# A change to a kernel

A Trainium2 kernel in raw Bass. Each change is traced through the code before it is run; then its result is given, and at the end why.

## The inputs

From the reference program:

~~~python
D_MODEL = 1024
BATCH = 1
SEQ = 256
DEPTH = 2
N_MIXERS = 2
RMS_EPS = 1e-6
FFN_HIDDEN = 2816
Q_BLOCK = 128
NEG = -1e30
MLA_HEADS = 16
MLA_Q_LORA = 384
MLA_KV_LORA = 256
MLA_NOPE = 64
MLA_ROPE = 32
MLA_V = 64
ROPE_THETA = 10000.0
NSA_HEADS = 16
NSA_GROUPS = 4
NSA_QK = 64
NSA_V = 64
CMP_BLOCK = 32
CMP_STRIDE = 16
CMP_HIDDEN = 128
SEL_BLOCK = 64
SEL_TOP_N = 16
WINDOW = 512
SEL_Q_CHUNK = 16
REL_BUCKETS = 32
REL_MAX_DIST = 128
DEPTH_2 = 1
MEM_LEN = 256
DA_HEADS = 8
DA_HEAD_DIM = 64
DA_QK = DA_HEADS * 2 * DA_HEAD_DIM
DA_V = DA_HEADS * 2 * DA_HEAD_DIM
SSD_EXPAND = 2
SSD_INNER = SSD_EXPAND * D_MODEL
SSD_HEAD_DIM = 64
SSD_HEADS = SSD_INNER // SSD_HEAD_DIM
SSD_GROUPS = 4
SSD_HEADS_PER_GROUP = SSD_HEADS // SSD_GROUPS
SSD_STATE = 128
SSD_CONV = 4
SSD_CHUNK = 128
SSD_CONV_DIM = SSD_INNER + 2 * SSD_GROUPS * SSD_STATE
XA_HEADS = 4
XA_HEAD_DIM = D_MODEL // XA_HEADS
D_FF = 2816
N_BRANCH = 2
NORM_EPS = 1e-6
SUBLN_EPS = 1e-5
_drawn_inputs = setup_inputs
def setup_inputs(seed=0):
    out = dict(first_inputs(seed))
    for name, value in second_inputs(seed + 1).items():
        if name != "x":
            out[name + "_2"] = value
    return out
def setup_inputs(seed=0):
    import zlib
    import numpy as np
    out = dict(_drawn_inputs(seed))
    spreads = {}
    factors = {'ffn_norm_a': 6.445,
     'mix_norm': 7.461,
     'ffn_norm_b': 7.504,
     'final_norm': 4.202,
     'mla_q_norm': 8.0,
     'mla_kv_norm': 8.0,
     'nsa_cmp_pos_k': 8.0,
     'ffn1_pre_g_2': 3.624,
     'ffn1_post_g_2': 5.114,
     'mix_pre_g_2': 2.88,
     'mix_post_g_2': 3.973,
     'b_gate_2': 8.0,
     'da_lambda_q1_2': 5.272,
     'da_lambda_k1_2': 8.0,
     'da_subln_g_2': 6.957,
     'ssd_conv_b_2': 3.891,
     'ssd_norm_g_2': 5.429,
     'xa_pre_g_2': 5.122,
     'xa_post_g_2': 20.623,
     'mem_norm_g_2': 3.28,
     'ffn2_pre_g_2': 31.783,
     'ffn2_post_g_2': 50.424,
     'nsa_cmp_pos_v': 4.361,
     'ssd_D_2': 8.0}
    for name, (base, spread) in spreads.items():
        noise = np.random.default_rng([zlib.crc32(name.encode()), seed]).standard_normal(out[name].shape)
        drawn = base * np.exp(spread * noise) if base else spread * noise
        out[name] = __import__('jax').numpy.asarray(drawn.astype(out[name].dtype))
    for name, factor in factors.items():
        out[name] = (out[name] * factor).astype(out[name].dtype)
    return out
~~~

## The kernel

This version passes the check below. Parts that the changes do not touch are left out, as marked.

~~~python
from contextlib import ExitStack, contextmanager
import numpy as np
import concourse.bass as bass
from concourse import mybir
F32 = mybir.dt.float32
F32R = mybir.dt.float32r
ACT = mybir.ActivationFunctionType
ALU = mybir.AluOpType
AX = mybir.AxisListType
P = 128
T = 256
D = 1024
DC = D // P
FF = 2816
FC = FF // P
HEADS = 16
# ... lines 17 to 21 left out
MLA_Q, MLA_KV, MLA_NOPE, MLA_ROPE, MLA_V = 384, 256, 64, 32, 64
NSA_GROUPS, CMP_BLOCK, CMP_STRIDE = 4, 32, 16
N_CMP = (T - CMP_BLOCK) // CMP_STRIDE + 1
# ... lines 25 to 27 left out
DA_HEADS = 8
SSD_HEADS, SSD_GROUPS, SSD_INNER = 32, 4, 2048
SSD_P = SSD_INNER // SSD_HEADS
SC = SSD_INNER // P
XBC = (SSD_INNER + 2 * SSD_GROUPS * P) // P
CONV = 4
XA_HEADS = 4
LAM_INIT = 0.8 - 0.6
NSA_QK, DA_QK, XA_HEAD_DIM = 64, 64, D // XA_HEADS
# ... lines 37 to 50 left out
    at = 0
# ... lines 52 to 61 left out
CONSTS = {}
def const_layout():
    at = 0
    for name, n in (("ident", P), ("ones", P), ("tri", P), ("mask", T), ("cos", T), ("sin", T), ("valid", 2 * N_CMP),
                    ("bucket", TOEP)):
        CONSTS[name] = (at, n)
        at += n
    return at
N_CONST = const_layout()
# ... lines 71 to 73 left out
        at, n = CONSTS[name]
# ... lines 75 to 83 left out
    row = p % half
# ... lines 85 to 123 left out
    turned = lambda w: np.concatenate([w[..., half:], w[..., :half]], axis=-1)
# ... lines 125 to 147 left out
    q, k, v, z, xbc, dt, gate = np.split(w, np.cumsum([D, D, D, SSD_INNER, XBC * P, SSD_HEADS]), axis=1)
# ... lines 149 to 165 left out
    vec = {
        "ffn_a0": cols(x["ffn_norm_a"][0]), "ffn_a1": cols(x["ffn_norm_a"][1]),
        "mix0": cols(x["mix_norm"][0]), "mix1": cols(x["mix_norm"][1]),
        "ffn_b0": cols(x["ffn_norm_b"][0]), "ffn_b1": cols(x["ffn_norm_b"][1]),
        "final": cols(x["final_norm"]), "cq": cols(x["mla_q_norm"]), "ckv": cols(x["mla_kv_norm"]),
        "pos_k": cols(x["nsa_cmp_pos_k"]), "pos_v": cols(x["nsa_cmp_pos_v"]),
# ... lines 172 to 183 left out
        at, n = VECS[name]
        vecs[:, at:at + n] = v
    at = VECS["lam"][0]
# ... lines 187 to 195 left out
class Steps:
    def __init__(self, sem):
        self.sem, self.n = sem, 0
    def step(self, engine, instruction):
        self.n += 1
        instruction.then_inc(self.sem, 1)
        engine.wait_ge(self.sem, self.n)
class Ring:
    def __init__(self, nc, ctx, w):
        def tiles(name, dt, n):
            return [ctx.enter_context(nc.sbuf_tensor(f"{name}{s}", [P, SLOT_TILES * P], dt)) for s in range(n)]
        self.raw, self.hi, self.lo = tiles("w_raw", F32, RAW), tiles("w_hi", F32R, CUT), tiles("w_lo", F32R, CUT)
        self.loaded = [ctx.enter_context(nc.semaphore(f"w_loaded{s}")) for s in range(RAW)]
        self.hi_done, self.lo_done, self.mm_done = (
            ctx.enter_context(nc.semaphore(n)) for n in ("w_hi_done", "w_lo_done", "mm_done"))
        self.source, self.first, self.chunk0, self.end, chunks = [], {}, {}, [], 0
# ... lines 212 to 252 left out
    def part(self, n, at, cols=P):
        return self.hi[n % CUT][:, at:at + cols], self.lo[n % CUT][:, at:at + cols]
def product(pe, out, still, moving, start, stop):
    pe.matmul(out, still[0], moving[0], start=start, stop=False)
    pe.matmul(out, still[0], moving[1], start=False, stop=False)
    return pe.matmul(out, still[1], moving[0], start=False, stop=stop)
class Pair:
    def __init__(self, hi, lo):
        self.hi, self.lo = hi, lo
    def at(self, c, t=slice(0, T)):
        return self.hi[:, c, t], self.lo[:, c, t]
def emit(nc, w, out, stop=None):
    root = ExitStack()
    uid = [0]
    in_use = []
    with root:
        def make(ctx):
            def sb(name, shape, dt=F32):
                uid[0] += 1
                return ctx.enter_context(nc.sbuf_tensor(f"{name}_{uid[0]}", shape, dt))
            return sb
        @contextmanager
        def scope():
            with ExitStack() as c:
                yield make(c)
        def semaphores(*names):
            uid[0] += 1
            new = [nc.alloc_semaphore(name=f"{n}_{uid[0]}") for n in names]
            in_use.extend(new)
            return new
# ... lines 283 to 286 left out
        def block():
            return nc.Block(no_gpsimd_drain=True)
# ... lines 289 to 291 left out
        pair = lambda s, name, n: Pair(s(name + "_hi", [P, n, T], F32R), s(name + "_lo", [P, n, T], F32R))
        h = sb("residual", [P, DC, T])
        xn = pair(sb, "x", DC)
# ... lines 295 to 300 left out
        consts = sb("consts", [P, N_CONST])
        eps_t = sb("eps", [P, 2])
        EPS = {1e-6: eps_t[:, 0:1], 1e-5: eps_t[:, 1:2]}
        bank = [root.enter_context(nc.psum_tensor(f"bank{i}", [P, 512], F32)) for i in range(8)]
# ... lines 305 to 307 left out
        def vec(name, i=0, n=1):
            at, _ = VECS[name]
            return vecs[:, at + i:at + i + n]
        ident, tri = const("ident"), const("tri")
        ones = sb("ones", [P, P])[:, :]
        consts_in = root.enter_context(nc.semaphore("consts_in"))
        class Tail:
            def __init__(self, gain=None, dst=None, total=h_sum, offset=0, squares=sq):
                self.gain, self.dst, self.total, self.offset, self.sq = gain, dst, total, offset, squares
                self.given, self.hi, self.added = semaphores("given", "tail_hi", "added")
            def act(self, act, m, src):
                act.wait_ge(self.given, m + 1)
                if m >= 2:
                    act.wait_ge(self.added, m - 1)
                last = act.activation(self.sq[:, m % 2, :], src, ACT.Square)
                if self.gain:
                    last = act.activation(self.dst.hi[:, m + self.offset, :], src, ACT.Copy, scale=self.gain(m))
                last.then_inc(self.hi, 1)
# ... lines 326 to 336 left out
        class Inverse:
            def __init__(self, n, eps=1e-6, total=h_sum, out=inv, tok=None, b=7):
                self.n, self.eps, self.total, self.out, self.tok, self.bank = n, eps, total, out, tok, bank[b]
                self.root = root_t
                self.summed, self.rooted, self.inverted = semaphores("summed", "rooted", "inverted")
            def pe(self, pe):
                last = pe.matmul(self.bank[:, 0:T], ones, self.total[:, :], start=True, stop=True)
                if self.tok is not None:
                    for t in range(2):
                        last = pe.matmul(self.bank[:, T + t:T + t + 1], self.total[:, t * P:(t + 1) * P], ones[:, 0:1],
                                         start=True, stop=True)
                last.then_inc(self.summed, 1)
            def act(self, act, used=None):
                act.wait_ge(self.summed, 1)
                if used:
                    act.wait_ge(used, 1)
                n = T if self.tok is None else T + 2
                act.activation(self.root[:, 0:n], self.bank[:, 0:n], ACT.Sqrt, bias=EPS[self.eps],
                               scale=1.0 / self.n).then_inc(self.rooted, 1)
            def dve(self, dve):
                dve.wait_ge(self.rooted, 1)
                last = dve.reciprocal(self.out[:, :], self.root[:, 0:T])
                if self.tok is not None:
                    last = dve.reciprocal(self.tok[:, :], self.root[:, T:T + 2])
                last.then_inc(self.inverted, 1)
                dve.wait_ge(self.inverted, 1)
        class Part:
            def __init__(self, name, kind, x, k, chunks, cols=T):
                self.name, self.kind, self.x, self.k, self.chunks, self.cols = name, kind, x, k, chunks, cols
# ... lines 366 to 389 left out
        def project(parts, leave, inverses=(), post=None, later=None, tail=None, tail_src=None, sp_first=None,
                    pe_first=None, act_first=None, pool=None, between=None):
            pe_at, act_at, dve_at = between or ({}, {}, {})
            chunks = [(p, j) for p in parts for j in range(p.chunks)]
            c0 = ring.chunk0[parts[0].name]
            ends = {ring.end[n] - c0 - 1: n for n in range(ring.blocks)}
            left, posted, step_d = semaphores("left", "posted", "step")
# ... lines 397 to 399 left out
            with block() as b:
                @b.sync
                def _(sp):
                    if sp_first:
                        sp_first(sp)
                    for n in range(first_n + RAW, last_n + RAW + 1):
                        ring.load(sp, n)
                if pool:
                    @b.gpsimd
                    def _(eng):
                        pool(eng)
                @b.tensor
                def _(pe):
# ... lines 413 to 416 left out
                    for i, (p, j) in enumerate(chunks):
                        if i >= 4:
                            pe.wait_ge(left, i - 3)
# ... lines 420 to 423 left out
                def _(act):
# ... lines 425 to 429 left out
                    for i in range(len(chunks)):
# ... lines 431 to 434 left out
                            t.act(act, m, tail_src(i))
                        if i == len(chunks) - 1:
                            ring.left_hi = ends[i] + CUT
                        elif i in ends:
                            ring.cut_hi(act, ends[i] + CUT)
                        for work in act_at.get(i, ()):
                            work(act)
# ... lines 442 to 448 stand in the diff
                    for i, (p, j) in enumerate(chunks):
                        dve.wait_ge(mm_done, c0 + i + 1)
                        last = leave(dve, steps, i, p.view(bank[i % 4]), posted)
                        if i in tails:
                            t, m = tails[i]
                            last.then_inc(t.given, 1)
                            dve.wait_ge(t.given, m + 1)
                            dve.sem_inc(left, 1)
                        else:
                            last.then_inc(left, 1)
# ... lines 459 to 474 left out
        def ffn(name, y=None, next_gain=None):
            gu0, dn0 = ring.first[name + "_gu"], ring.first[name + "_dn"]
            gu_c, dn_c = ring.chunk0[name + "_gu"], ring.chunk0[name + "_dn"]
            scaled, silu_done, prod_done, hid_hi, hid_lo, out_done = semaphores(
                "scaled", "silu_done", "prod_done", "hid_hi", "hid_lo", "out_done")
            one = Inverse(D)
            dst = h if y is None else y
# ... lines 482 to 486 left out
            with scope() as s:
# ... lines 488 to 492 left out
                with block() as b:
# ... lines 494 to 571 left out
                    def _(dve):
# ... lines 573 to 578 left out
                        def scale(i, j):
                            dve.wait_ge(mm_done, i + (gu_c + 1))
                            dve.tensor_tensor(gur[:, j, :].rearrange("p (a t) -> p a t", a=2),
                                              bank[j][:, :].rearrange("p (a t) -> p a t", a=2), twice,
                                              ALU.mult).then_inc(scaled, 1)
# ... lines 584 to 613 left out
                        for m in range(DC):
# ... lines 615 to 617 left out
                            if y is None:
                                dve.scalar_tensor_tensor(out=h[:, m, :], in0=o, scalar=0.5, in1=h[:, m, :],
                                                         op0=ALU.mult, op1=ALU.add).then_inc(tail.given, 1)
# ... lines 621 to 628 left out
        def add_normed(y, gain, factor, next_gain, n=D):
            one = Inverse(n)
            tail = Tail(next_gain, xn) if next_gain else None
            normed, out_ready, stored = semaphores("normed", "out_ready", "stored")
            given = tail.given if tail else out_ready
            with block() as b:
                @b.tensor
                def _(pe):
                    one.pe(pe)
                @b.scalar
                def _(act):
                    one.act(act)
                    for c in range(DC):
                        if tail:
                            tail.act(act, c, h[:, c, :])
                @b.vector
                def _(dve):
                    one.dve(dve)
                    def add(c):
                        dve.wait_ge(normed, c + 1)
                        dve.scalar_tensor_tensor(out=h[:, c, :], in0=y[:, c, :], scalar=factor, in1=h[:, c, :],
                                                 op0=ALU.mult, op1=ALU.add).then_inc(given, 1)
                    for c in range(DC + 2):
                        if c < DC:
                            dve.scalar_tensor_tensor(out=y[:, c, :], in0=y[:, c, :], scalar=gain(c), in1=inv[:, :],
                                                     op0=ALU.mult, op1=ALU.mult).then_inc(normed, 1)
                        if 0 <= c - 1 < DC:
                            add(c - 1)
                        if tail and 0 <= c - 2:
                            tail.dve(dve, c - 2, h[:, c - 2, :])
                if not tail:
                    @b.sync
                    def _(sp):
                        for c in range(DC):
# ... lines 663 to 712 stand in the diff
            n = len(jobs)
            w0 = P if causal else T
            width = T + w0
            NP, NT = 4, 3
            rows = ((1, 0, T), (0, T, w0))
            cuts = [(T, 0), (0, P)] + ([(P, 2 * P)] if causal else [(T + P, 2 * P), (P, 3 * P)])
            chunks_of = lambda j: sorted({o[0] for o in jobs[j]["outs"]}) if jobs[j]["evict"] else []
            with scope() as s:
# ... lines 721 to 727 left out
                with block() as b:
                    @b.gpsimd
                    def _(pool):
                        pool.memset(zero[:, :], 0.0).then_inc(d_step, 1)
                    @b.tensor
                    def _(pe):
# ... lines 734 to 742 left out
                        def turn(j):
                            pe.wait_ge(p_ready, j + 1)
                            if j >= 2:
                                pe.wait_ge(pt_ready, j - 1)
                            for a, c in cuts:
                                last = pe.transpose(bank[2 + j % 2][:, c:c + P], pr[:, j % NP, a:a + P], ident)
                            last.then_inc(t_ready, 1)
# ... lines 750 to 778 left out
                    def _(dve):
# ... lines 780 to 782 left out
                        dve.wait_ge(d_step, 1)
                        def peak(j):
# ... lines 785 to 787 left out
                            for i, (q, at, keys) in enumerate(rows):
                                add = jobs[j]["add"]
                                m = zero[:, 0:keys] if add is None else add[:, T - keys:T]
                                dve.tensor_tensor_reduce(
                                    out=sc[:, j % 2, at:at + keys], in0=bank[j % 2][:, at:at + keys], in1=m,
                                    scale=-scale, scalar=3e38, op0=ALU.add, op1=ALU.min,
                                    accum_out=nm[:, j % 2, i:i + 1]).then_inc(s_max, 1)
                        def weigh(j):
                            dve.wait_ge(exp_done, 2 * (j + 1))
                            steps.step(dve, dve.reciprocal(cf[:, j % 2, :], sm[:, j % NP, :]))
                            if jobs[j].get("coef") is not None:
                                steps.step(dve, dve.tensor_tensor(cf[:, j % 2, :], cf[:, j % 2, :], jobs[j]["coef"], ALU.mult))
                            for i, (q, at, keys) in enumerate(rows):
                                last = dve.tensor_scalar(pr[:, j % NP, at:at + keys], pr[:, j % NP, at:at + keys],
# ... lines 802 to 808 stand in the diff
                        for j in range(n + 4):
                            if j < n:
                                peak(j)
                            if 0 <= j - 1 < n:
                                weigh(j - 1)
                            if 0 <= j - 4 < n:
                                leave(j - 4)
                    @b.scalar
                    def _(act):
                        ring.flush_hi(act)
                        def exps(j):
                            if j >= NP:
                                act.wait_ge(t_ready, j - NP + 1)
                            for i, (q, at, keys) in enumerate(rows):
                                act.wait_ge(s_max, 2 * j + i + 1)
                                act.activation(pr[:, j % NP, at:at + keys], sc[:, j % 2, at:at + keys], ACT.Exp,
                                               bias=nm[:, j % 2, i:i + 1], scale=-1.0,
                                               accum_out=sm[:, j % NP, i:i + 1]).then_inc(exp_done, 1)
                        def copies(j):
                            act.wait_ge(t_ready, j + 1)
                            if j >= NT:
                                act.wait_ge(v_done, j - NT + 1)
                            act.activation(pt[:, j % NT, :], bank[2 + j % 2][:, 0:width], ACT.Copy).then_inc(pt_ready, 1)
# ... lines 832 to 838 stand in the diff
                            if 0 <= j - 2 < n:
                                copies(j - 2)
                            if 0 <= j - 3 < n:
                                leave(j - 3)
        def times(dve, dst, o, r=inv, factor=1.0):
            if factor == 1.0:
                return dve.tensor_tensor(dst, o, r[:, :], ALU.mult)
            return dve.scalar_tensor_tensor(out=dst, in0=o, scalar=factor, in1=r[:, :], op0=ALU.mult, op1=ALU.mult)
        def times_tok(dve, dst, o, r=inv_tok):
# ... lines 848 to 854 left out
        gain = lambda name: (lambda c: vec(name, c))
        def start():
            x_in, = semaphores("x_in")
            tail = Tail(gain("ffn_a0"), xn)
            with block() as b:
                @b.sync
                def _(sp):
                    sp.dma_start(vecs[:, :], w["vecs"]).then_inc(x_in, 16)
                    sp.dma_start(h[:, :, :], w["xT"]).then_inc(x_in, 16)
                    for n in range(2):
                        ring.load(sp, n)
                    sp.dma_start(consts[:, :], w["consts"]).then_inc(consts_in, 16)
                    ring.load(sp, 2)
                @b.gpsimd
                def _(pool):
                    pool.memset(ones, 1.0)
                @b.scalar
                def _(act):
                    act.wait_ge(x_in, 32)
                    for m in range(DC):
                        tail.act(act, m, h[:, m, :])
                        if m == DC - 1:
                            for n in range(CUT - 1):
                                ring.cut_hi(act, n)
                    ring.left_hi = CUT - 1
# ... lines 880 to 992 left out
                    def act_first(act):
                        act.wait_ge(rel_mm, 1)
                        act.activation(ext[:, :], bank[4][0:HEADS, 0:TOEP], ACT.Copy).then_inc(rel_out, 1)
# ... lines 996 to 1124 left out
        def activated(name, dst, func, bias=None):
            def leave(dve, steps, i, o, posted):
                return times(dve, dst[:, i, :], o)
            def post(act, i, left, posted):
                act.wait_ge(left, i + 1)
                act.activation(dst[:, i, :], dst[:, i, :], func, bias=bias(i)).then_inc(posted, 1)
            return leave, post
        def two_branches(next_gain):
            with scope() as s:
                mixed = s("mixed", [P, DC, T])
                with scope() as s2:
                    gate = s2("gate", [P, DC, T])
# ... lines 1137 to 1141 left out
                    def leave(dve, steps, i, o, posted):
                        if i < 16:
                            return times(dve, qk[:, i, :], o, factor=DA_QK ** -0.5 if i < 8 else 1.0)
                        return times_tok(dve, v[:, :, (i - 16) * 256:(i - 15) * 256], o)
                    project([Part("da_qk", "f", xn.at, DC, 16), Part("da_v", "t", xn.at, DC, 4, 256)], leave,
                            inverses=[Inverse(D, tok=inv_tok)])
                    lam, d_step = semaphores("lambda", "lam_step")
                    g_sub = s2("subln_gain", [P, 1])
                    with block() as b:
                        @b.vector
                        def _(dve):
                            steps = Steps(d_step)
                            at, _ = VECS["lam"]
                            dve.tensor_tensor(prod[:, :], vecs[0:64, at:at + 4:2], vecs[0:64, at + 1:at + 4:2], ALU.mult).then_inc(lam, 1)
# ... lines 1156 to 1161 left out
                        def _(pe):
                            pe.wait_ge(lam, 1)
                            pe.matmul(bank[0][:, 0:2], ones[0:64, :], prod[:, :], start=True, stop=True).then_inc(lam, 1)
                        @b.scalar
                        def _(act):
                            act.wait_ge(lam, 2)
                            act.activation(ex[:, :], bank[0][:, 0:2], ACT.Exp).then_inc(lam, 1)
                    oT = s2("heads_out", [P, DC, T])
                    on = pair(s2, "subln", DC)
                    jobs = []
                    for hd in range(DA_HEADS):
                        for i in range(2):
                            r = 64 * i
                            jobs.append(dict(
# ... lines 1176 to 1187 stand in the diff
                        if i == DC:
                            dve.wait_ge(posted, DC)
                        return dve.tensor_tensor(mixed[:, i - DC, :], o, gate[:, i - DC, :], ALU.mult)
                    def post(act, i, left, posted):
# ... lines 1192 to 1198 stand in the diff
                with scope() as s2:
# ... lines 1200 to 1244 stand in the diff
        def ssd(y):
            xs = y
            with scope() as s:
                bcT = s("b_and_c", [P, 2 * SSD_GROUPS, T])
                dt_raw = s("dt_raw", [P, 2, SSD_HEADS])
                with scope() as s2:
                    padded = s2("padded", [P, 2, CONV - 1 + T])
                    acc = s2("conv", [P, 2, T])
                    pad, tapped, conv, fin = semaphores("pad", "tapped", "conv", "conv_out")
                    def pool(eng):
                        eng.memset(padded[:, :, :], 0.0).then_inc(pad, 1)
                    def leave(dve, steps, i, o, posted):
# ... lines 1257 to 1263 left out
                    def post(act, i, left, posted):
                        if i < XBC:
                            act.wait_ge(left, i + 1)
                            if i >= 2:
                                act.wait_ge(fin, i - 1)
                            act.activation(acc[:, i % 2, :], padded[:, i % 2, 0:T], ACT.Identity,
                                           scale=vec("conv_w", i * CONV), bias=vec("conv_b", i)).then_inc(tapped, 1)
                        if 1 <= i:
                            k = i - 1
                            act.wait_ge(conv, k + 1)
                            act.activation(xs[:, k, :] if k < SC else bcT[:, k - SC, :], acc[:, k % 2, :], ACT.Silu).then_inc(fin, 1)
                    def later(dve, steps, i, left):
# ... lines 1276 to 1279 left out
                        dve.wait_ge(left, i + 1)
# ... lines 1281 to 1286 left out
                    project([Part("xbc", "f", xn.at, DC, XBC), Part("dt", "t", xn.at, DC, 1, SSD_HEADS)], leave,
                            post=post, later=later, pool=pool)
                scan(s, xs, y, bcT, dt_raw)
        def scan(s, xs, y, bcT, dt_raw):
            H = SSD_HEADS
# ... lines 1292 to 1306 left out
                def _(act):
                    steps = Steps(step_a)
                    steps.step(act, act.activation(a_neg[:, :], vec("A_log", 0, H), ACT.Exp))
                    act.wait_ge(dt_ok, 1)
                    steps.step(act, act.activation(u[:, 1], u[:, 1], ACT.Exp))
                    act.activation(u[:, 1], u[:, 1], ACT.Ln, bias=1.0).then_inc(dt_ok, 1)
                    act.wait_ge(cs_ok, 2)
                    act.activation(decay[:, :], decay[:, :], ACT.Exp).then_inc(cs_ok, 1)
# ... lines 1315 to 1381 left out
            with block() as b:
# ... lines 1383 to 1413 left out
                def _(dve):
# ... lines 1415 to 1425 left out
                    def masked(k):
# ... lines 1427 to 1435 left out
                        dve.tensor_tensor(cs1[:, k % NB, :, :], cs1[:, k % NB, :, :], wide, ALU.mult).then_inc(m_ok, 1)
                    def leave(k):
                        dve.wait_ge(y_ok, k + 1)
                        for i in range(2):
                            c = 2 * k + i
                            dve.scalar_tensor_tensor(out=y[:, c, :], in0=xs[:, c, :], scalar=vec("ssd_D", c),
                                                     in1=bank[4 + 2 * (k % 2) + i][:, 0:T], op0=ALU.mult,
                                                     op1=ALU.add).then_inc(y_out, 1)
# ... lines 1444 to 1460 left out
        def cross_attention(next_gain):
            with scope() as s:
                q = s("q", [P, DC, T])
                k = s("k", [P, DC, T])
                v = s("v", [P, 2, D])
                with scope() as s2:
                    mem = s2("memory", [P, DC, T])
                    mn = pair(s2, "memory", DC)
# ... lines 1469 to 1484 stand in the diff
                for hd in range(XA_HEADS):
                    jobs.append(dict(
                        scores=[(q[:, 2 * hd + i, :], k[:, 2 * hd + i, :]) for i in range(2)], add=None,
                        first=True, last=True, evict=True,
                        outs=[(2 * hd + i, 0, P, lambda kb, c=2 * hd + i: v[:, kb, c * P:(c + 1) * P]) for i in range(2)]))
                attention(jobs, oT, causal=False)
                project([Part("xa_o", "f", oT.at, DC, DC)], lambda dve, steps, i, o, posted: dve.tensor_copy(y[:, i, :], o),
                        tail=Tail(), tail_src=lambda i: y[:, i, :])
                add_normed(y, gain("xa_post"), 1.0, next_gain)
        def final_norm(next_gain):
            one, tail = Inverse(D), Tail(next_gain, xn)
            with block() as b:
                @b.tensor
                def _(pe):
                    one.pe(pe)
                @b.scalar
                def _(act):
                    one.act(act)
                    for c in range(DC):
                        tail.act(act, c, h[:, c, :])
                @b.vector
                def _(dve):
                    one.dve(dve)
                    for c in range(DC + 1):
                        if c < DC:
                            dve.scalar_tensor_tensor(out=h[:, c, :], in0=h[:, c, :], scalar=vec("final", c), in1=inv[:, :],
                                                     op0=ALU.mult, op1=ALU.mult).then_inc(tail.given, 1)
# ... lines 1512 to 1538 left out
                    def _(sp):
                        sp.dma_start(out, h[:, :, :]).then_inc(stored, 16)
                        sp.wait_ge(stored, 16)
# ... lines 1542 to 1556 left out
~~~

## The check

Each version is built for the chip and then run in the instruction-level simulator with its race detector on. The run must end, and the outputs must be finite and agree with the reference within bounds. A version can fail by a data race, a semaphore race, a deadlock, NaN or inf, wrong values, a read of memory that it has not written, or a refusal by the build. The simulator fills memory that was never written with NaN and refuses most reads of bytes that still belong to an earlier tile.

## Change 1, to the kernel above

~~~diff
--- before.py
+++ after.py
@@ -442,7 +442,7 @@
                 @b.vector
                 def _(dve):
                     steps = Steps(step_d)
-                    steps.left = left
+                    steps.left, steps.posted = left, posted
                     for v in inverses:
                         v.dve(dve)
                     ring.flush_lo(dve)
@@ -663,50 +663,102 @@
                             sp.wait_ge(out_ready, c + 1)
                             sp.dma_start(out[:, c, :], h[:, c, :]).then_inc(stored, 16)
                         sp.wait_ge(stored, 16 * DC)
-        def norm_groups(src, dst, gain, chunks, groups, eps):
-            n = chunks * groups
-            squared, summed, rooted, scaled, hi_done, d_step = semaphores(
-                "squared", "summed", "rooted", "scaled", "cut_hi", "norm_step")
-            with scope() as s:
-                sqs = s("group_squares", [P, 4, T])
-                rt = s("root", [P, groups, T])
-                with block() as b:
-                    @b.scalar
-                    def _(act):
-                        for c in range(n):
-                            if c >= 4:
-                                act.wait_ge(summed, c - 3)
-                            act.activation(sqs[:, c % 4, :], src[:, c, :], ACT.Square).then_inc(squared, 1)
-                        for g in range(groups):
-                            act.wait_ge(summed, (g + 1) * chunks)
-                            act.activation(rt[:, g, :], bank[g][:, 0:T], ACT.Sqrt, bias=EPS[eps],
-                                           scale=1.0 / (chunks * P)).then_inc(rooted, 1)
-                        for c in range(n):
-                            act.wait_ge(scaled, c + 1)
-                            act.activation(dst.hi[:, c, :], src[:, c, :], ACT.Copy).then_inc(hi_done, 1)
-                    @b.tensor
-                    def _(pe):
-                        for c in range(n):
-                            pe.wait_ge(squared, c + 1)
-                            pe.matmul(bank[c // chunks][:, 0:T], ones, sqs[:, c % 4, :], start=c % chunks == 0,
-                                      stop=c % chunks == chunks - 1).then_inc(summed, 1)
-                    @b.vector
-                    def _(dve):
-                        steps = Steps(d_step)
-                        def lo(c):
-                            dve.wait_ge(hi_done, c + 1)
-                            dve.tensor_tensor(dst.lo[:, c, :], src[:, c, :], dst.hi[:, c, :].bitcast(F32), ALU.subtract)
-                        for g in range(groups):
-                            dve.wait_ge(rooted, g + 1)
-                            steps.step(dve, dve.reciprocal(rt[:, g, :], rt[:, g, :]))
-                            for c in range(g * chunks, (g + 1) * chunks):
-                                dve.scalar_tensor_tensor(out=src[:, c, :], in0=src[:, c, :], scalar=gain(c), in1=rt[:, g, :],
-                                                         op0=ALU.mult, op1=ALU.mult).then_inc(scaled, 1)
-                                if c >= 2:
-                                    lo(c - 2)
-                        for c in range(max(n - 2, 0), n):
-                            lo(c)
-        def attention(jobs, oT, scale=1.0, causal=True):
+        class GroupNorm:
+            def __init__(self, s, src, dst, gain, chunks, groups, eps, first=0, buffers=8,
+                         before=None):
+                self.src, self.dst, self.gain, self.chunks, self.groups = src, dst, gain, chunks, groups
+                self.eps, self.first, self.n, self.buffers, self.before = eps, first, chunks * groups, buffers, before
+                self.sqs = s("group_squares", [P, buffers, T])
+                self.tok = s("group_inverse_tokens", [P, 2, groups])
+                self.row = s("group_inverse_rows", [groups, T])
+                (self.squared, self.summed, self.rooted, self.inverted, self.turned, self.rows, self.spread_, self.scaled,
+                 self.hi, self.lo) = semaphores("squared", "summed", "rooted", "inverted", "turned", "rows", "spread",
+                                                "scaled", "norm_hi", "norm_lo")
+            def square(self, c):
+                def act(act):
+                    if c >= self.buffers:
+                        act.wait_ge(self.summed, c - self.buffers + 1)
+                    act.activation(self.sqs[:, c % self.buffers, :], self.src[:, self.first + c, :], ACT.Square
+                                   ).then_inc(self.squared, 1)
+                return act
+            def sums(self, c):
+                def pe(pe):
+                    pe.wait_ge(self.squared, c + 1)
+                    g = c // self.chunks
+                    for t in range(2):
+                        last = pe.matmul(bank[4 + t][:, g:g + 1], self.sqs[:, c % self.buffers, t * P:(t + 1) * P],
+                                         ones[:, 0:1], start=c % self.chunks == 0, stop=c % self.chunks == self.chunks - 1)
+                    last.then_inc(self.summed, 1)
+                return pe
+            def root(self, act):
+                act.wait_ge(self.summed, self.n)
+                for t in range(2):
+                    last = act.activation(self.tok[:, t, :], bank[4 + t][:, 0:self.groups], ACT.Sqrt, bias=EPS[self.eps],
+                                          scale=1.0 / (self.chunks * P))
+                last.then_inc(self.rooted, 1)
+            def invert(self, dve):
+                dve.wait_ge(self.rooted, 1)
+                dve.reciprocal(self.tok[:, :, :], self.tok[:, :, :]).then_inc(self.inverted, 1)
+            def turn(self, pe):
+                pe.wait_ge(self.inverted, 1)
+                if self.before:
+                    pe.wait_ge(self.before.scaled, self.before.n)
+                for t in range(2):
+                    last = pe.transpose(bank[6][0:self.groups, t * P:(t + 1) * P], self.tok[:, t, :], ident)
+                last.then_inc(self.turned, 1)
+            def copy(self, act):
+                act.wait_ge(self.turned, 1)
+                act.activation(self.row[:, :], bank[6][0:self.groups, 0:T], ACT.Copy).then_inc(self.rows, 1)
+            def spread(self, g):
+                def pe(pe):
+                    pe.wait_ge(self.rows, 1)
+                    if g >= 2:
+                        pe.wait_ge(self.scaled, (g - 1) * self.chunks)
+                    r = consts[0:self.groups, CONSTS["ident"][0] + g:CONSTS["ident"][0] + g + 1]
+                    pe.matmul(bank[7 - g % 2][:, 0:T], bass.AP(r.tensor, r.offset, [r.ap[0], [0, P]]), self.row[:, :],
+                              start=True, stop=True).then_inc(self.spread_, 1)
+                return pe
+            def scale(self, c):
+                def dve(dve):
+                    g, at = c // self.chunks, self.first + c
+                    dve.wait_ge(self.spread_, g + 1)
+                    dve.scalar_tensor_tensor(out=self.src[:, at, :], in0=self.src[:, at, :], scalar=self.gain(at),
+                                             in1=bank[7 - g % 2][:, 0:T], op0=ALU.mult, op1=ALU.mult).then_inc(self.scaled, 1)
+                    if c >= 2:
+                        self.rest(c - 2)(dve)
+                return dve
+            def cut(self, c):
+                def act(act):
+                    act.wait_ge(self.scaled, c + 1)
+                    act.activation(self.dst.hi[:, self.first + c, :], self.src[:, self.first + c, :], ACT.Copy).then_inc(self.hi, 1)
+                return act
+            def rest(self, c):
+                def dve(dve):
+                    at = self.first + c
+                    dve.wait_ge(self.hi, c + 1)
+                    dve.tensor_tensor(self.dst.lo[:, at, :], self.src[:, at, :], self.dst.hi[:, at, :].bitcast(F32),
+                                      ALU.subtract).then_inc(self.lo, 1)
+                return dve
+            def done(self, pe):
+                pe.wait_ge(self.lo, self.n)
+            def into(self, between, sums_at, spread_at):
+                pe_at, act_at, dve_at = between
+                for c, i in enumerate(sums_at):
+                    pe_at.setdefault(i, []).append(self.sums(c))
+                last = sums_at[-1]
+                act_at.setdefault(last - 1, []).append(self.root)
+                dve_at.setdefault(last - 1, []).append(self.invert)
+                pe_at.setdefault(last + 1, []).append(self.turn)
+                act_at.setdefault(last, []).append(self.copy)
+                for c in range(0, self.n, 2):
+                    i = spread_at + c // 2
+                    for g in sorted({c // self.chunks, (c + 1) // self.chunks}):
+                        if g * self.chunks >= c:
+                            pe_at.setdefault(i + 1, []).append(self.spread(g))
+                    dve_at.setdefault(i, []).extend([self.scale(c), self.scale(c + 1)])
+                    act_at.setdefault(i, []).extend([self.cut(c), self.cut(c + 1)])
+                dve_at.setdefault(spread_at + self.n // 2, []).extend([self.rest(self.n - 2), self.rest(self.n - 1)])
+        def attention(jobs, oT, scale=1.0, causal=True, plain=False):
             (s_ready, s_max, exp_done, p_ready, t_ready, pt_ready, v_done, o_ready, o_hi, o_done, d_step) = semaphores(
                 "s_ready", "s_max", "exp_done", "p_ready", "t_ready", "pt_ready", "v_done", "o_ready", "o_hi", "o_done",
                 "attn_step")
@@ -802,7 +854,7 @@
                                                          cf[:, j % 2, i:i + 1], None, ALU.mult)
                             last.then_inc(p_ready, 1)
                         def leave(j):
-                            for chunk in chunks_of(j):
+                            for chunk in chunks_of(j) if not plain else ():
                                 dve.wait_ge(o_hi, chunk + 1)
                                 dve.tensor_tensor(oT.lo[:, chunk, :], bank[4 + chunk % 4][:, 0:T],
                                                   oT.hi[:, chunk, :].bitcast(F32), ALU.subtract).then_inc(o_done, 1)
@@ -832,7 +884,8 @@
                         def leave(j):
                             for chunk in chunks_of(j):
                                 act.wait_ge(o_ready, chunk + 1)
-                                act.activation(oT.hi[:, chunk, :], bank[4 + chunk % 4][:, 0:T], ACT.Copy).then_inc(o_hi, 1)
+                                act.activation(oT[:, chunk, :] if plain else oT.hi[:, chunk, :], bank[4 + chunk % 4][:, 0:T],
+                                               ACT.Copy).then_inc(o_done if plain else o_hi, 1)
                         for j in range(n + 3):
                             if j < n:
                                 exps(j)
@@ -1176,12 +1229,10 @@
                                 scores=[(qk[r:r + 64, hd, :], qk[r:r + 64, 8 + hd, :])], add=const("mask"),
                                 coef=neg_lam[:, :] if i else None, first=i == 0, last=i == 1, evict=i == 1,
                                 outs=[(hd, 0, P, lambda kb, hd=hd: v[:, kb, hd * P:(hd + 1) * P])]))
-                    attention(jobs, on)
-                    with block() as b:
-                        @b.vector
-                        def _(dve):
-                            dve.tensor_tensor(oT[:, :, :], on.hi[:, :, :].bitcast(F32), on.lo[:, :, :].bitcast(F32), ALU.add)
-                    norm_groups(oT, on, lambda c: g_sub[:, :], 1, DA_HEADS, 1e-5)
+                    attention(jobs, oT, plain=True)
+                    norm = GroupNorm(s2, oT, on, lambda c: g_sub[:, :], 1, DA_HEADS, 1e-5)
+                    between = ({DC: [norm.done]}, {}, {})
+                    norm.into(between, [1] * DC, 2)
                     def leave(dve, steps, i, o, posted):
                         if i < DC:
                             return times(dve, gate[:, i, :], o)
@@ -1192,7 +1243,8 @@
                         if i < DC:
                             act.wait_ge(left, i + 1)
                             act.activation(gate[:, i, :], gate[:, i, :], ACT.Sigmoid, bias=vec("b_gate", i)).then_inc(posted, 1)
-                    project([Part("gate_a", "f", xn.at, DC, DC), Part("br_attn", "f", on.at, DC, DC)], leave, post=post)
+                    project([Part("gate_a", "f", xn.at, DC, DC), Part("br_attn", "f", on.at, DC, DC)], leave, post=post,
+                            act_first=lambda act: [norm.square(c)(act) for c in range(DC)], between=between)
                 y = s("y", [P, SC, T])
                 ssd(y)
                 yn = pair(s, "y", SC)
@@ -1200,45 +1252,56 @@
                     gate = s2("gate", [P, DC, T])
                     tmp = s2("tmp", [P, 2, T])
                     zt = s2("z", [P, 2, T])
+                    mp = pair(s2, "mixed", DC)
+                    multiplied, mixed_hi = semaphores("multiplied", "mixed_hi")
+                    G2 = SSD_GROUPS // 2
+                    norms = []
+                    for k in range(2):
+                        norms.append(GroupNorm(s2, y, yn, lambda c: vec("ssd_g", c), SC // SSD_GROUPS, G2, 1e-5,
+                                               first=SC // 2 * k, buffers=2, before=norms[0] if k else None))
+                    first_out = SC + DC
+                    between = ({first_out: [v.done for v in norms]}, {}, {})
+                    for k, v in enumerate(norms):
+                        v.into(between, [c + SC // 2 * k + 4 for c in range(SC // 2)], SC // 2 * k + 12)
                     def leave(dve, steps, i, o, posted):
-                        if i >= 2:
-                            dve.wait_ge(posted, i - 1)
-                        if i >= SC:
-                            return times(dve, gate[:, i - SC, :], o)
-                        return times(dve, tmp[:, i % 2, :], o)
+                        if i < first_out:
+                            if i >= 2:
+                                dve.wait_ge(posted, i - 1)
+                            return times(dve, gate[:, i - SC, :] if i >= SC else tmp[:, i % 2, :], o)
+                        if i == first_out:
+                            dve.wait_ge(posted, first_out)
+                        if i >= first_out + 2:
+                            dve.wait_ge(steps.left, i - 1)
+                        m = i - first_out
+                        steps.step(dve, dve.tensor_tensor(tmp[:, i % 2, :], o, gate[:, m, :], ALU.mult))
+                        return dve.tensor_tensor(mixed[:, m, :], mixed[:, m, :], tmp[:, i % 2, :], ALU.add)
                     def post(act, i, left, posted):
                         act.wait_ge(left, i + 1)
+                        if i >= first_out:
+                            m = i - first_out
+                            act.activation(mp.hi[:, m, :], mixed[:, m, :], ACT.Copy).then_inc(mixed_hi, 1)
+                            return
                         if i >= SC:
                             act.activation(gate[:, i - SC, :], gate[:, i - SC, :], ACT.Sigmoid,
                                            bias=vec("b_gate", DC + i - SC)).then_inc(posted, 1)
-                            return
-                        if i >= 2:
-                            act.wait_ge(multiplied, i - 1)
-                        act.activation(zt[:, i % 2, :], tmp[:, i % 2, :], ACT.Silu).then_inc(posted, 1)
-                    multiplied, posted_all = semaphores("multiplied", "posted_z")
+                        else:
+                            if i >= 2:
+                                act.wait_ge(multiplied, i - 1)
+                            act.activation(zt[:, i % 2, :], tmp[:, i % 2, :], ACT.Silu).then_inc(posted, 1)
+                        c = i - 2
+                        if 0 <= c < SC:
+                            act.wait_ge(multiplied, c + 1)
+                            norms[c // (SC // 2)].square(c % (SC // 2))(act)
                     def later(dve, steps, i, left):
                         if i < SC:
-                            dve.wait_ge(later.posted, i + 1)
+                            dve.wait_ge(steps.posted, i + 1)
                             dve.tensor_tensor(y[:, i, :], y[:, i, :], zt[:, i % 2, :], ALU.mult).then_inc(multiplied, 1)
-                    def leave_z(dve, steps, i, o, posted):
-                        later.posted = posted
-                        return leave(dve, steps, i, o, posted)
-                    project([Part("z", "f", xn.at, DC, SC), Part("gate_s", "f", xn.at, DC, DC)], leave_z, post=post, later=later)
-                    norm_groups(y, yn, lambda c: vec("ssd_g", c), SC // SSD_GROUPS, SSD_GROUPS, 1e-5)
-                    mp = pair(s2, "mixed", DC)
-                    hi_done, lo_tmp = semaphores("mixed_hi", "mixed_ready")
-                    def leave(dve, steps, i, o, posted):
-                        if i >= 2:
-                            dve.wait_ge(steps.left, i - 1)
-                        steps.step(dve, dve.tensor_tensor(tmp[:, i % 2, :], o, gate[:, i, :], ALU.mult))
-                        return dve.tensor_tensor(mixed[:, i, :], mixed[:, i, :], tmp[:, i % 2, :], ALU.add)
-                    def post(act, i, left, posted):
-                        act.wait_ge(left, i + 1)
-                        act.activation(mp.hi[:, i, :], mixed[:, i, :], ACT.Copy).then_inc(hi_done, 1)
-                    def later(dve, steps, i, left):
-                        dve.wait_ge(hi_done, i + 1)
-                        dve.tensor_tensor(mp.lo[:, i, :], mixed[:, i, :], mp.hi[:, i, :].bitcast(F32), ALU.subtract)
-                    project([Part("br_ssd", "f", yn.at, SC, DC)], leave, post=post, later=later)
+                        if i >= first_out:
+                            m = i - first_out
+                            dve.wait_ge(mixed_hi, m + 1)
+                            dve.tensor_tensor(mp.lo[:, m, :], mixed[:, m, :], mp.hi[:, m, :].bitcast(F32), ALU.subtract)
+                    project([Part("z", "f", xn.at, DC, SC), Part("gate_s", "f", xn.at, DC, DC),
+                             Part("br_ssd", "f", yn.at, SC, DC)], leave, post=post, later=later, between=between)
                     project([Part("mix_out", "f", mp.at, DC, DC)], lambda dve, steps, i, o, posted: dve.tensor_copy(y[:, i, :], o),
                             tail=Tail(), tail_src=lambda i: y[:, i, :])
                 add_normed(y, gain("mix_post"), 1.0, next_gain)
@@ -1469,16 +1532,22 @@
                     m_in, = semaphores("memory_in")
                     def sp_first(sp):
                         sp.dma_start(mem[:, :, :], w["memT"]).then_inc(m_in, 16)
-                        sp.wait_ge(m_in, 16)
-                    project([Part("xa_q", "f", xn.at, DC, DC)],
-                            lambda dve, steps, i, o, posted: times(dve, q[:, i, :], o, factor=XA_HEAD_DIM ** -0.5),
-                            inverses=[Inverse(D)], sp_first=sp_first)
-                    norm_groups(mem, mn, lambda c: vec("mem", c), DC, 1, 1e-6)
+                    norm = GroupNorm(s2, mem, mn, lambda c: vec("mem", c), DC, 1, 1e-6)
+                    between = ({DC: [norm.done]}, {}, {})
+                    norm.into(between, [1] * 4 + [2] * 4, 4)
                     def leave(dve, steps, i, o, posted):
                         if i < DC:
-                            return dve.tensor_copy(k[:, i, :], o)
-                        return dve.tensor_copy(v[:, :, (i - DC) * 256:(i - DC + 1) * 256], o)
-                    project([Part("xa_k", "f", mn.at, DC, DC), Part("xa_v", "t", mn.at, DC, 4, 256)], leave)
+                            return times(dve, q[:, i, :], o, factor=XA_HEAD_DIM ** -0.5)
+                        if i < 2 * DC:
+                            return dve.tensor_copy(k[:, i - DC, :], o)
+                        return dve.tensor_copy(v[:, :, (i - 2 * DC) * 256:(i - 2 * DC + 1) * 256], o)
+                    def act_first(act):
+                        act.wait_ge(m_in, 16)
+                        for c in range(DC):
+                            norm.square(c)(act)
+                    project([Part("xa_q", "f", xn.at, DC, DC), Part("xa_k", "f", mn.at, DC, DC),
+                             Part("xa_v", "t", mn.at, DC, 4, 256)], leave,
+                            inverses=[Inverse(D)], sp_first=sp_first, act_first=act_first, between=between)
                 oT = pair(s, "heads_out", DC)
                 y = s("y", [P, DC, T])
                 jobs = []
~~~

### Trace

1. Hunks in order.
- 442: `steps.posted` added.
- 663: `norm_groups` becomes `GroupNorm`; buffers `sqs`, `tok`, `row`; banks 4, 5 (sums), 6 (transpose), 6, 7 (spread); ten semaphores. `attention` gains `plain`.
- 802, 832: with `plain`, DVE `leave` is empty and ACT copies to `oT` with `o_done`.
- 1176, 1192: DA norm (chunks 1, groups 8) folded into the gate_a/br_attn projection; the hi+lo add block goes.
- 1200: two SSD norms (chunks 4, groups 2, buffers 2) inside one z/gate_s/br_ssd projection; `mp` allocated earlier.
- 1469: memory norm (chunks 8, groups 1) inside one xa_q/xa_k/xa_v projection; the SP wait on `m_in` moves to ACT.

2. Hook placement. `act_at[i]` runs at the end of ACT trip i. The places of `pe_at` and `dve_at` are left out; `into` pairs `pe_at[i + 1]` with `dve_at[i]`, which fits PE hooks running ahead of chunk i + 1's matmuls.

3. `plain` attention. ACT waits `o_ready`, copies bank 4 + chunk % 4 to `oT[:, chunk, :]` and adds 1 to `o_done`: one increment per chunk, as DVE gave before. All 8 chunks are written (`outs` = hd, evict at i == 1). The squares read `oT` in a later block. Counts agree.

4. Accumulation in `sums`. Do two groups share a bank while open? The flag is `start=c % self.chunks == 0`; group g writes column g of banks 4 and 5. The Trainium skill (PSUM — Partial Sum Buffer) states that a first matmul clears the written-bits of the whole bank on the quadrants written, not the data.
- DA: chunks 1, every matmul is start and stop; 8 columns each overwritten, data of earlier columns kept.
- SSD: c = 0 starts column 0, c = 1..3 add; c = 4 starts column 1 and clears column 0's bits, but column 0 is complete and is only read afterwards. c = 5..7 add to column 1.
- Memory: one group, c = 0..7. t = 0 and t = 1 sit in different banks.
No group resumes after another's start.

5. DA schedule, `sums_at = [1]*8`, `spread_at = 2`, last = 1. ACT: `act_first` 8 squares (buffers 8, no wait); act_at[0] `root`; act_at[1] `copy`; act_at[2..5] cuts. DVE: dve_at[0] `invert`; dve_at[2..5] scales; dve_at[6] rest 6, 7. PE: pe_at[1] sums; pe_at[2] `turn`; pe_at[3] spread 0, 1; pe_at[4] spread 2, 3; and so on.
Cycle? `root` needs PE at 1, which needs only `squared`. `copy` in ACT trip 1 needs `turn` at PE 2, which needs `invert` in DVE trip 0, after `root`. Spread 0 at PE 3 needs `rows`, given in ACT trip 1 after `left >= 2`. Spread 2 at PE 4 waits `scaled >= 1`, spread 3 `scaled >= 2`; both come from DVE trip 2, needing `spread_ >= 2` from PE 3. Chunk 4 waits `left >= 1`. `scale(2)` calls `rest(0)`, waiting `hi >= 1` from act_at[2]. The chain runs forward.

6. Banks 6, 7 in DA. Spread 0 writes bank 7, spread 1 bank 6; bank 6 was read by `copy`, ordered by `pe.wait_ge(self.rows, 1)`. Spread g overwrites the bank of g − 2, read by scale(g − 2), which gives `scaled` = g − 1; the wait is `(g - 1) * 1`. DVE reads bank 7 while PE writes bank 6: distinct banks. `scale` overwrites `src` that `square` read; the chain squared → summed → rooted → inverted → turned → rows → spread_ orders it. `done` at PE 8 waits `lo >= 8`: rests 0..5 inside scales, 6 and 7 at dve_at[6], total 8.

7. Operands. `turn`: `tok[:, t, :]` is [128, groups] fp32, output [groups, 128] at partition 0. `spread`: stationary operand is ident column g on `groups` partitions with free step 0, count 128; so out[m, :] = row[g, :]. Partitions come from `r.ap[0]`, dim 0, as the Trainium skill (SBUF — State Buffer) requires; the step 0 stays in the partition. Whether the builder takes a step-0 stationary operand the Trainium skill does not say; this remains open. `scale` has one PSUM tensor input.

8. SSD schedule. Norm 0: sums at PE 4..11, root ACT 10, invert DVE 10, turn PE 12, copy ACT 11, spreads PE 13 and 15, scales DVE 12..15, rests 16. Norm 1: sums 12..19, root 18, turn 20, copy 19, spreads 21 and 23, scales 20..23, rests 24 − no: `spread_at + n // 2` = 20 + 4 = 24.
- That puts norm 1's rest(6), rest(7) in dve_at[24], while `done` sits in pe_at[24] (`first_out` = 24) and waits `lo >= 8`. DVE trip 24 opens with `dve.wait_ge(mm_done, c0 + i + 1)`, that is chunk 24 finished, then `leave`.
- For DA: dve_at[6], done at 8. For norm 1 the hook is in the same trip as `done`.

9. Is step 8 a cycle? Chunk 24 is br_ssd chunk 0, contracting over `yn.at` for all 16 chunks, hi and lo, so `done` must precede its matmuls. The printed DVE loop has the `mm_done` wait as the first line of the trip, `leave` next, and the `left` increment; the left-out lines 459 to 474, holding `later` and the hooks, follow. So dve_at[24] runs after the wait for `mm_done >= c0 + 25`. PE, at pe_at[24], waits `lo >= 8` of norm 1, which stands at 6 until dve_at[24]. Recount: n = 8; c = 0, 2, 4, 6 give i = 20, 21, 22, 23; rests inside scale(2..7) are 0..5, six increments; the last two at key 24. If pe_at[24] runs ahead of chunk 24's matmuls, PE waits for DVE and DVE for PE.

10. Where does pe_at[i] run? If it ran after chunk i's matmuls, `done` at key DC in DA would come after br_attn chunk 0 had read `on`, and at key 24 chunk 24 would read `yn.lo[:, 14:16]` before any write. The printed PE loop opens with the `left` wait, and the key choice `{DC: [norm.done]}` matches the first consuming chunk, so hooks ahead of the matmuls is the reading the code supports. A lagged call of `dve_at` is only later, and does not help. The left-out lines after the loop cannot run before trip 24's wait.

11. Memory norm: `sums_at[-1]` = 2, `spread_at` = 4, n = 8: scales at DVE 4..7, final rests at `4 + 4` = 8, and `done` at pe_at[DC] = 8. The same cycle, later in the program. `Inverse(D)` uses bank 7 early; spread 0 at PE 5 follows `copy` on ACT. `mem` is guarded by `act.wait_ge(m_in, 16)`.

12. Remaining SSD points. `square(c)` in post i = c + 2 waits `multiplied >= c + 1` and `summed >= c − 1`; sums(c) at PE c + 4 waits `squared`. Norm 1's first sums at PE 12 overwrite bank 4 column 0, read by norm 0's root; `turn` of norm 0 comes first in pe_at[12] (appended for k = 0) and waits `inverted`, after `rooted`. Norm 1's `turn` waits `before.scaled >= 8` before writing bank 6. `posted` totals 24, matching `wait_ge(posted, first_out)`. SBUF grows by `mp` held longer and the norm buffers; the total cannot be formed.

13. Weighing. The values and bank order of the new norm hold. The cycle at chunk 24 of the SSD projection is certain on every schedule if PE hooks precede the chunk and DVE hooks follow the `mm_done` wait; the hook lines are unseen, and a refusal over space or the step-0 operand would come earlier. The forecast is a deadlock: PE on `lo >= 8`, DVE on `mm_done`.

Verdict before the run: it deadlocks (chance of passing: 17 in 100).

### Result

The version deadlocked.

~~~text
DeadlockException: Deadlock detected!
simulate(): machine quiescent with 6 timeline(s) still parked — deadlock:
  Core 0: PE waits for DVE, DVE waits for PE.
  The program has branches, so an instruction said to be still to come may never run.
  Core 0: PE is stuck at I-15299 (EventSemaphore, just before kernel.py:256): norm_lo_195 (Sem182) is 6 and must be >= 8. DVE I-16126 (TensorTensor, kernel.py:739) would add 1, but comes 4 instructions after I-16119, where DVE is stuck; 1 more instruction would add to it.
  Core 0: DVE is stuck at I-16119 (EventSemaphore, just before kernel.py:1276): mm_done (Sem105) is 345 and must be >= 346. PE I-15347 (Matmult, kernel.py:258) would add 1, but comes 48 instructions after I-15299, where PE is stuck; 63 more instructions would add to it.
  Core 0: PL is stuck at I-16207 (EventSemaphore): barrier_Pool_Activation_PE_DVE_SP_gather (Sem96) is 0 and must be >= 4. SP I-16205 (EventSemaphore, just before kernel.py:228) would add 1, but comes 8 instructions after I-14612, where SP is stuck; 43 more instructions would add to it.
  Core 0: SP is stuck at I-14612 (DMACopy, kernel.py:228): w_lo_done (Sem104) is 269 and must be >= 270. DVE I-16124 (TensorTensor, kernel.py:241) would add 1, but comes 3 instructions after I-16119, where DVE is stuck; 51 more instructions would add to it.
  Core 0: ACT is stuck at I-15888 (Activation, kernel.py:1282): left_196 (Sem183) is 24 and must be >= 25. DVE I-16122 (TensorTensor, kernel.py:1277) would add 1, but comes 2 instructions after I-16119, where DVE is stuck; 7 more instructions would add to it.
~~~

## Trying a fix

Steps 8 and 9 found it: PE needs `norm_lo_195` 8, has 6; DVE's last two rests are in trip 24, behind `mm_done` 346, which PE's chunk must give. Starting `spread_at` one trip earlier supplies them by trip 23; step 11's memory norm needs the same.

~~~diff
--- before.py
+++ after.py
@@ -1263,5 +1263,5 @@
                     between = ({first_out: [v.done for v in norms]}, {}, {})
                     for k, v in enumerate(norms):
-                        v.into(between, [c + SC // 2 * k + 4 for c in range(SC // 2)], SC // 2 * k + 12)
+                        v.into(between, [c + SC // 2 * k + 4 for c in range(SC // 2)], SC // 2 * k + 11)
                     def leave(dve, steps, i, o, posted):
                         if i < first_out:
@@ -1535,5 +1535,5 @@
                     norm = GroupNorm(s2, mem, mn, lambda c: vec("mem", c), DC, 1, 1e-6)
                     between = ({DC: [norm.done]}, {}, {})
-                    norm.into(between, [1] * 4 + [2] * 4, 4)
+                    norm.into(between, [1] * 4 + [2] * 4, 3)
                     def leave(dve, steps, i, o, posted):
                         if i < DC:
~~~

The last rests move to DVE trips 23 and 7, ahead of `done` at 24 and 8. The first `spread` now shares a PE hook with `turn`, which `into` appends first; `copy` likewise precedes the first cuts on ACT. PE then waits for ACT trips 11, 19 and 2, whose printed waits need no later chunk. The left-out ring waits and a race hidden by the deadlock remain risks. Buffer sizes do not change, so passing is more likely than not. Chance of passing: 82 in 100.

The patched version passed the check.

The run confirms that the projections now end and that the values agree; the patched version was not run on a chip. The patch cures the cycle. It gives up one trip of slack: PE waits for `copy` before chunks 12, 20 and 4, not one chunk later. The try's remark that the first `spread` shares a hook with `turn`, and `copy` with the first cuts, holds only for the two SSD norms. In the memory norm `turn` stays at PE 3 and the first `spread` is at PE 4, while `copy` is in ACT trip 2 and the first cuts are in ACT trip 3. The memory edit was never run alone. `into` still files the last rests one trip after the last scales, so a new call site must leave that room.

## Why change 1 failed

The rule, from the printed loop and confirmed by the message: an increment that PE needs before chunk i must be issued in a DVE trip below i, because DVE opens trip i by waiting for that chunk's matmuls.

Before the change, `norm_groups` ran in a block of its own between two projections, so its last subtractions waited on no chunk that needed them. The DA norm keeps this distance, with key 6 against 8.

A chip would hang too: the Trainium skill (Debugging Trainium Hangs) names unsatisfiable semaphore waits as a cause.

The trace in hindsight. Steps 8 and 9 decided it, and step 11 carried the same arithmetic to the memory norm. Steps 2, 9 and 10 rested on left-out hook lines; the message confirms both placements, PE stuck ahead of the matmul and DVE's increment behind the `mm_done` wait. The build accepted the step-0 stationary operand (step 7) and the SBUF total (step 12), and the passing run bears out that operand's values in the simulator; its behaviour on a chip is not run. The cycle of step 11 was never reached, and the patched version lacks it, its key being 7.

To carry over. When work is folded into a projection loop through per-trip hooks, compute the trip of the last increment a PE hook waits for. It must be below the PE hook's trip when the PE hook runs ahead of that chunk's matmuls and the producer opens each trip by waiting on them; check every call site's numbers.
